# A change to a kernel

A Trainium2 kernel in raw Bass. Each change is traced through the code before it is run; then its result is given, and at the end why.

## The inputs

From the reference program:

~~~python
D_MODEL = 2048
BATCH = 1
SEQ = 256
DEPTH = 1
MEM_LEN = 256
RWKV_HEADS = 16
RWKV_HEAD_DIM = 64
RWKV_WIDTH = RWKV_HEADS * RWKV_HEAD_DIM
ATT_Q_HEADS = 16
ATT_KV_HEADS = 4
ATT_HEAD_DIM = 64
ATT_WIDTH = ATT_Q_HEADS * ATT_HEAD_DIM
ATT_KV_WIDTH = ATT_KV_HEADS * ATT_HEAD_DIM
MIX_WIDTH = RWKV_WIDTH + ATT_WIDTH
WINDOW = 128
BLOCK = 128
DECAY_RANK = 96
ICLR_RANK = 96
VRES_RANK = 64
GATE_RANK = 256
GN_EPS = 64e-5
RWKV_COLS = 3 * RWKV_WIDTH + 2 * DECAY_RANK + 2 * ICLR_RANK + GATE_RANK
IN_COLS = RWKV_COLS + ATT_WIDTH + 2 * ATT_KV_WIDTH
N_BUCKETS = 32
MAX_DISTANCE = 128
XATT_HEADS = 4
XATT_HEAD_DIM = 128
XATT_WIDTH = XATT_HEADS * XATT_HEAD_DIM
N_GROUPS = 4
EXPERTS_PER_GROUP = 8
TOP_K = 2
D_EXPERT = 512
EPS = 1e-6
NEG_INF = -1e30
kernel_name = "hymba_rwkv7_swa_hmoe_encoder"
~~~

The reference program's inputs, by name, type and shape:

~~~text
x: float32 [1, 256, 2048]
mem: float32 [1, 256, 2048]
w_in: float32 [1, 2048, 5248]
shift_prev: float32 [1, 3712]
shift_next: float32 [1, 3712]
decay_w0: float32 [1, 2, 1024]
decay_w2: float32 [1, 2, 96, 1024]
iclr_a0: float32 [1, 2, 1024]
iclr_a2: float32 [1, 2, 96, 1024]
gate_w2: float32 [1, 256, 1024]
vres_v0: float32 [0, 1024]
vres_w1: float32 [0, 1024, 64]
vres_w2: float32 [0, 64, 1024]
k_k: float32 [1, 1024]
k_a: float32 [1, 1024]
r_k: float32 [1, 1024]
ln_x_gain: float32 [1, 1024]
ln_x_bias: float32 [1, 1024]
att_sink: float32 [1, 16]
att_out_gain: float32 [1, 1024]
rel_bias_table: float32 [32, 16]
w_out: float32 [1, 2048, 2048]
norm_mix: float32 [1, 2048]
norm_xatt: float32 [1, 2048]
mem_norm: float32 [1, 2048]
xatt_wq: float32 [1, 2048, 512]
xatt_wk: float32 [1, 2048, 512]
xatt_wv: float32 [1, 2048, 512]
xatt_wo: float32 [1, 512, 2048]
norm_moe: float32 [1, 2048]
router_coarse_w: float32 [1, 2048, 4]
router_coarse_b: float32 [1, 4]
router_fine_w: float32 [1, 2048, 32]
router_fine_b: float32 [1, 4, 8]
expert_w_gate: float32 [1, 4, 8, 2048, 512]
expert_w_up: float32 [1, 4, 8, 2048, 512]
expert_w_down: float32 [1, 4, 8, 512, 2048]
final_norm: float32 [2048]
~~~

## The kernel

This version passes the check below. Parts that the changes do not touch are left out, as marked.

~~~python
import math
from contextlib import ExitStack
import numpy as np
import concourse.bass as bass
from concourse import mybir
F32 = mybir.dt.float32
I32 = mybir.dt.int32
ALU = mybir.AluOpType
ACT = mybir.ActivationFunctionType
AX = mybir.AxisListType
ds = bass.ds
P = 128
D, T, TB = 2048, 256, 2
# ... lines 14 to 22 left out
NE, NG, EPG, F = 32, 4, 8, 512
# ... lines 24 to 29 left out
ID, BO, MK, SM, SU, ON, IO, TV, LT, HB, TH, IC = 0, 128, 256, 512, 768, 896, 1024, 1088, 1092, 1156, 1157, 1161
# ... lines 31 to 71 left out
        self.before = self.base + self.n
# ... lines 73 to 80 left out
def encoder(nc, a, out):
    with ExitStack() as ctx:
        def sb(name, shape, dt=F32):
            return ctx.enter_context(nc.sbuf_tensor(name, shape, dt))
        def sem(name):
            return ctx.enter_context(nc.semaphore(name))
        ring = sb("ring", [P, 3, SLOT])
        wide = sb("wide", [P, SLOT])
        hnT = wide[:, 0:SLOT // 2].rearrange("p (c t) -> p c t", t=T)
        tokA = sb("tokA", [P, TB, D])
        rest = sb("rest", [P, 40 * T])
        rkv = rest[:, 0:24 * T].rearrange("p (c t) -> p c t", t=T)
        aa = rest[:, 24 * T:40 * T].rearrange("p (z c t) -> p z c t", z=2, t=T)
        sw = wide[:, SLOT // 2:SLOT].rearrange("p (z c t) -> p z c t", z=2, t=T)
        gg = sb("gg", [P, CT, T])
        tmp = sb("tmp", [P, 2064])
        cst = sb("cst_sb", [P, NCST])
        prm = sb("prm", [P, 208])
        dprm = sb("dprm", [P, 40])
        st = sb("st", [P, 64])
        exps = sb("exps", [P, 32])
        warm = sb("warm", [P, 1])[:]
        ps = ctx.enter_context(nc.psum_tensor("ps", [P, 8, 512], F32))
        ident = cst[:, ID:ID + P]
        tokB = sw[:].rearrange("p z c t -> p z (c t)")
        ringf = ring[:].rearrange("p s n -> p (s n)")
        tokAf = tokA[:].rearrange("p b d -> p (b d)")
        rkvf = rest[:, 0:24 * T]
        def slot_k(s, n=F):
            return ring[:, s, 0:KD * n].rearrange("p (k n) -> p k n", n=n)
        def slot_d(s):
            return ring[:, s, :].rearrange("p (k n) -> p k n", n=D)
        dw2 = rkvf[0:DR, 0:2048].rearrange("p (z c) -> p z c", z=2)
        aw2 = rkvf[0:DR, 2048:4096].rearrange("p (z c) -> p z c", z=2)
        gw2 = rkvf[:, 4096:6144].rearrange("p (k c) -> p k c", k=2)
# ... lines 116 to 122 stand in the diff
        late = ring[:, 2, :]
        bias = late[:, 0:4 * BAND].rearrange("p (i e j) -> p i e j", i=2, e=2)
        prob = late[:, 1536:2560].rearrange("p (i e j) -> p i e j", i=2, e=2)
        probT = late[:, 2560:3584].rearrange("p (i e b q) -> p i e b q", i=2, e=2, b=2)
        yaT = hnT[:, CT:KD, :]
        Vtok = hnT[:, 0:CT, :].rearrange("p c t -> p (c t)").rearrange("p (b n) -> p b n", b=2)
        relw = late[0:AH, 3584:4096]
        bucket = late[0:32, 4096:4608]
        band = late[0:AH, 4608:5120]
        relT = late[0:32, 5120:5136]
        negm = late[:, 5136:5168].rearrange("p (b h) -> p b h", b=2)
        den = late[:, 5168:5200].rearrange("p (b h) -> p b h", b=2)
        skt = late[:, 5200:5232].rearrange("p (b h) -> p b h", b=2)
        sinkb = late[:, 5232:5248]
        yajunk = late[:, 0:2048].rearrange("p (b c) -> p b c", b=2)
        ya = late[:, 5632:7680].rearrange("p (b c) -> p b c", b=2)
        sht_late = late[:, 7680:8192].rearrange("p (i t) -> p i t", t=T)
        early = ring[:, 1, :]
        GG = early[:, 0:2048].rearrange("p (g e i m t) -> p g e i m t", g=4, e=2, i=2, m=2)
        GB, GK = GG[:, :, :, 0], GG[:, :, :, 1]
        XB = early[:, 2048:3072].rearrange("p (g e n) -> p g e n", g=4, e=2)
        X = early[:, 3072:4096].rearrange("p (g m e n) -> p g m e n", g=4, m=2, e=2)
        PRN = [early[:, o:o + 1536].rearrange("p (g e k n) -> p g e k n", g=4, e=2, k=3) for o in (4096, 5632)]
        TT = early[:, 7168:7424].rearrange("p (g n) -> p g n", g=4)
        AR = late[:, 0:1024].rearrange("p (z m t) -> p z m t", z=2, m=2)
        BT = late[:, 1024:1536].rearrange("p (z t) -> p z t", z=2)
        KT = late[:, 1536:2048].rearrange("p (z t) -> p z t", z=2)
        BKh = late[:, 2048:3072].rearrange("p (m z t) -> p m z t", m=2, z=2)
        NB = late[:, 3072:4608].rearrange("p (g n) -> p g n", g=4)
        SS = late[:, 5120:5376].rearrange("p (z i n) -> p z i n", z=2, i=2)
        RH = late[:, 7680:8192].rearrange("p (g t) -> p g t", g=4)
        nrm_ = tmp[:, 0:5 * T].rearrange("p (i t) -> p i t", t=T)
        Yp, DEV, VAR, DSQ, BNS = (nrm_[:, i] for i in range(5))
        ew = tokAf[:, 0:4096].rearrange("p (i t) -> p i t", t=T)
        (KKR, SQ, CS0, CS1, Q0, Q1, QA, E_R0, E_B0, E_A0, E_R1, E_B1, E_A1, KD0, KD1, BON) = range(16)
# ... lines 158 to 216 left out
        gathered h_out landed_b up_rest dn_lo dn_hi out_done zeroed prm_tr prm_ok dve_chain dve_chain2 act_chain
        sq_done var_done std_done rw_nrm rw_vare rw_std hn_done hn_tr hn_ev_a hn_ev_v tile_mm tile_ev tile_sh lora_act
        lora_mm lora_ev v_tr v_ev rel_mm rel_ok sc_mm sc_sum sc_max pr_done pt_tr pt_ev o_mm ya_done ya_sq ya_hn
# ... lines 220 to 224 left out
        S = {n: sem(n) for n in names}
        PLACE = (ring[:, 2, :], ring[:, 0, :], rest[:, 0:SLOT], ring[:, 1, :])
# ... lines 227 to 234 left out
        def rows(eng, part, done="par_in"):
# ... lines 236 to 244 left out
            eng.wait_ge(S["zeroed"], 1)
# ... lines 246 to 248 left out
        def _(sp):
# ... lines 250 to 253 left out
            for n in range(19):
                s = where[n]
                src, w = stream[n]
                dst = slot_d(s) if w == D else slot_k(s, w)
# ... lines 258 to 266 left out
                if n in (3, 4):
                    for j in range(4):
                        d = dst[:, :, P * j:P * j + P].rearrange("p k (e n) -> p k e n", e=2)
# ... lines 270 to 272 left out
                else:
                    sp.dma_start(dst, src).then_inc(landed[s], 16)
            def gate_up(m, name, e):
                sp.dma_start(PLACE[m % 4], a[name][ds(e, 1)].rearrange("o (p k) n -> p (o k n)", p=P)).then_inc(PLACE_SEM[m % 4], 16)
            def down(m, e):
                dst = PLACE[m % 4].rearrange("p (h x) -> p h x", h=2)
                src = a["wd"][ds(e, 1)].rearrange("o (h p c) n -> p (o h) (c n)", h=2, p=P)
                sp.dma_start(dst, src).then_inc(PLACE_SEM[m % 4], 16)
# ... lines 281 to 284 left out
            def quad(q, j0, begins=False, ends=False):
                for r in range(4):
# ... lines 287 to 294 left out
                    elif ends and r == 3:
                        for h, done in ((0, PLACE_SEM[2]), (1, S["up_rest"])):
                            c = slice(SLOT // 2 * h, SLOT // 2 * h + SLOT // 2)
# ... lines 298 to 301 left out
                    if ends and r == 3:
                        last = a["wd"][NE - 1].rearrange("(h p c) n -> p h c n", h=2, p=P)
                        for n, h, done in ((0, 0, PLACE_SEM[3]), (0, 1, S["dn_lo"]), (1, 0, S["dn_hi"]), (1, 1, S["dn_hi"])):
                            c = slice(D // 2 * n, D // 2 * n + D // 2)
# ... lines 306 to 314 left out
            for q in range(4):
                dst = PLACE[3].rearrange("p (k q n) -> p k q n", q=4, n=F)[:, :, q]
                src = a["wg"][1].rearrange("(p k q) n -> p k q n", p=P, q=4)[:, :, q]
                sp.wait_ge(S["xw_mm"], 2 * q + 2)
                sp.dma_start(dst, src).then_inc(S["gate_rest"] if q < 3 else PLACE_SEM[3], 16)
# ... lines 320 to 328 left out
            for part, k0, k1 in ((1, 0, 4), (2, 4, 8), (3, 8, KD - KA)):
                c = slice(F * k0, F * k1)
# ... lines 331 to 337 left out
                    sp.wait_ge(S["m_up"], 2)
                sp.dma_start(in_d(1)[:, k, :], rows_[:, k // 2, k % 2, :]).then_inc(S["dn_lo"] if k < 3 else PLACE_SEM[1], 16)
            for n in range(2):
                c = slice(D // 2 * n, D // 2 * n + D // 2)
                src = a["wg"][2].rearrange("(p k r) n -> p k (r n)", p=P, r=D // F)
                sp.wait_ge(S["m_dn"], 2 + n)
                sp.dma_start(in_d(2)[:, :, c], src[:, :, c]).then_inc(S["gate_rest"] if n == 0 else PLACE_SEM[2], 16)
            sp.wait_ge(S["m_gate"], 3)
            gate_up(7, "wu", 2)
            sp.wait_ge(S["m_up"], 3)
            down(8, 2)
            sp.wait_ge(S["m_dn"], 5)
            gate_up(9, "wg", 3)
            sp.wait_ge(S["m_gate"], 4)
            gate_up(10, "wu", 3)
            sp.wait_ge(S["m_up"], 4)
            down(11, 3)
            with sp.Fori(1, NE // 4 - 1) as q:
                quad(q, 4 * q)
            quad(NE // 4 - 1, NE - 4, ends=True)
            with sp.If(blocks > 1):
                with sp.Fori(1, blocks) as b:
                    quad(0, b * NE, begins=True)
                    with sp.Fori(1, NE // 4 - 1) as q:
                        quad(q, b * NE + 4 * q)
                    quad(NE // 4 - 1, b * NE + (NE - 4), ends=True)
            ov = out.rearrange("(b p) d -> p b d", p=P)
            for b in range(TB):
                for n, done in ((0, "fin_a"), (1, "fin_o")):
                    q = slice(D // 2 * n, D // 2 * n + D // 2)
                    sp.wait_ge(S[done], 2 * b + 2)
                    sp.dma_start(ov[:, b, q], tokA[:, b, q]).then_inc(S["out_done"], 16)
            sp.wait_ge(S["out_done"], 16 * 4)
        @block.gpsimd
        def _(pool):
            pool.memset(warm, 1.0)
# ... lines 374 to 383 stand in the diff
            pool.dma_start(sinkb, bass.AP(tensor=a["att_sink"].tensor, offset=0, ap=[[0, P], [1, AH]])).then_inc(S["rel_in"], 16)
            pool.wait_ge(S["rel_ok"], 1)
            pool.dma_start(wrel.ap(), relw).then_inc(S["wrel_out"], 16)
            pool.wait_ge(S["wrel_out"], 16)
            for jq in range(8):
                if jq >= 2:
                    pool.wait_ge(S["sc_sum"], 2 * jq - 2)
                toep = bass.AP(tensor=wrel, offset=512 * (8 * (jq // 4) + jq % 4), ap=[[1, P], [4 * 512, 2], [1, BAND]])
                pool.dma_start(bias[:, jq % 2], toep).then_inc(S[f"bias_in{jq % 2}"], 16)
            pool.wait_ge(S["ya_done"], 18)
            pool.wait_ge(S["ya_sq"], 3)
            pool.memset(late[:, 3072:5632], 0.0).then_inc(S["zeroed"], 1)
            eye = cst[:, IC:IC + CH].unsqueeze(1).broadcast_to([P, 2, CH])
            for n in range(4 * CT):
                pool.wait_ge(S["rw_mask"], n + 1)
                pool.tensor_tensor(PRN[1][:, n % 4, :, 1, :], GB[:, n % 4, :, 0, :], eye, ALU.add).then_inc(S["rw_r1"], 1)
            pool.wait_ge(S["rw_tte"], 4 * CT)
            pool.dma_start(tokA[:], a["x"].rearrange("(b p) d -> p b d", p=P)).then_inc(S["x2_in"], 16)
            pool.dma_start(memtok, a["mem"].rearrange("(b p) d -> p b d", p=P)).then_inc(S["mem_in"], 16)
            pool.wait_ge(S["hn_tr"], 16)
            pool.dma_start(gain_fin, bass.AP(tensor=a["final_norm"].tensor, offset=0, ap=[[0, P], [1, D]])).then_inc(S["gain_in"], 16)
            pool.dma_start(wr[:, :, 0:NG], a["wc"].rearrange("(k p) n -> p k n", p=P)).then_inc(S["route_in"], 16)
            pool.dma_start(wr[:, :, NG:NR], a["wf"].rearrange("(k p) n -> p k n", p=P)).then_inc(S["route_in"], 16)
            pool.dma_start(gain_moe, a["norm_moe"].rearrange("(p k) -> p k", p=P)).then_inc(S["route_in"], 16)
            pool.dma_start(rb[:, 0:NG], bass.AP(tensor=a["bc"].tensor, offset=0, ap=[[0, P], [1, NG]])).then_inc(S["route_in"], 16)
            pool.dma_start(rb[:, NG:NR], bass.AP(tensor=a["bf"].tensor, offset=0, ap=[[0, P], [1, NE]])).then_inc(S["route_in"], 16)
            for n in range(8):
                q, b = n // 2, n % 2
                pool.wait_ge(S["xw_add"], n + 1)
                pool.tensor_copy(tokB[:, b, :].rearrange("p (k q) -> p k q", k=KD)[:, :, 32 * q:32 * q + 32],
                                 tokA[:, b, F * q:F * q + F].rearrange("p (q k) -> p k q", k=KD)).then_inc(S["r_rows"], 1)
            pool.wait_ge(S["r_mm"], 1)
            pool.memset(xg, 0.0).then_inc(S["zeroed"], 1)
            pool.wait_ge(S["zeroed"], 5)
            pool.wait_ge(S["h_out"], 16 * TB)
            def gather():
                pool.indirect_dma_start(xg, None, h_dram.ap(), bass.IndirectOffsetOnAxis(sidx[:, 0:1], 0),
                                        bounds_check=T - 1, oob_is_err=False).then_inc(S["gathered"], 16)
            pool.wait_ge(S["r_cnt"], 1)
            pool.wait_ge(S["m_tr"], 1)
            gather()
            pool.wait_ge(S["r_cntv"], 1)
            blocks = pool.value_load(nblk[0:1, 0:1], min_val=1, max_val=T // CAP)
            with pool.Fori(0, blocks) as b:
                with pool.Fori(0, NE // 2) as d:
                    duo = b * (NE // 2) + d
                    pool.wait_ge(S["gathered"], 16 * duo + 16)
                    pool.sem_inc(S["pool_step"], 1)
                    pool.wait_ge(S["r_cnt"], duo + 2)
                    pool.wait_ge(S["m_tr"], 4 * duo + 5)
                    pool.sem_inc(S["pool_step"], 1)
                    gather()
            pool.wait_ge(S["gathered"], blocks * (8 * NE) + 16)
        def stat(n, k):
            return st[:, n * 6 + 2 * k:n * 6 + 2 * k + 2]
        LORA_BANKS = ((2, 3, 4), (5, 6, 7))
        NORMS = [(tokA, tokB, tokB, hnT, P_MIX), (memtok, tokB, memtok, memT, P_MEM),
                 (tokA, tokB, tokB, hnT, P_XATT)]
        S_BANK = (4, 0)
        WO_BANK, TR_BANK = (0, 1, 2, 3, 4, 5, 0, 1), (0, 1, 2, 3, 4, 5, 2, 3)
        @block.scalar
        def _(act):
            ac = Chain(act, S["act_chain"])
            A = nc.scalar.activation
            act.dma_start(cst[:], a["cst"]).then_inc(S["cst_in"], 16)
            rows(act, 0)
            A(warm, warm, ACT.Sqrt)
            def squares(n, ready, value):
                src, junk = NORMS[n][0], NORMS[n][1]
                act.wait_ge(ready, value)
                for b in range(TB):
                    A(junk[:, b, :], src[:, b, :], ACT.Square, accum_out=stat(n, 0)[:, b:b + 1]).then_inc(S["sq_done"], 1)
            def std(n, turn_):
                act.wait_ge(S["var_done"], turn_)
                A(stat(n, 2), stat(n, 1), ACT.Sqrt).then_inc(S["std_done"], 1)
            def turned(n):
                dst, g = NORMS[n][3], NORMS[n][4]
                for k in range(2, KD, 4):
                    act.wait_ge(S["hn_tr"], KD // 2 * n + k // 2 + 1)
                    for c in (k, k + 1):
                        src = ps[:, k // 2, T * (c % 2):T * (c % 2) + T]
                        ins = A(dst[:, c, :], src, ACT.Copy, scale=prm[:, g + c:g + c + 1])
                    ins.then_inc(S["hn_ev_a"], 1)
            for b in range(TB):
                act.wait_ge(S[f"x_in{b}"], 16)
                A(tokB[:, b, :], tokA[:, b, :], ACT.Square, accum_out=stat(0, 0)[:, b:b + 1]).then_inc(S["sq_done"], 1)
                act.wait_ge(S["first_var"], b + 1)
                A(stat(0, 2)[:, b:b + 1], stat(0, 1)[:, b:b + 1], ACT.Sqrt).then_inc(S["first_std"], 1)
            act.wait_ge(S["prm_ok"], 1)
            turned(0)
            def tile_raw(m, n, rows_):
                act.wait_ge(S["tile_mm"], m + 1)
                if n >= 2:
                    act.wait_ge(S["tile_sh"], n - 1)
                A(raw[0:rows_, n % 2, 1:T + 1], ps[0:rows_, m % 2, 0:T], ACT.Copy).then_inc(S["tile_ev"], 1)
            def lora_out(c):
                act.wait_ge(S["lora_mm"], c + 1)
                b0, b1, b2 = LORA_BANKS[c % 2]
                for z in range(2):
                    A(sw[:, z, c, :], ps[:, b0, T * z:T * z + T], ACT.Sigmoid, bias=prm[:, P_W0 + 8 * z + c:P_W0 + 8 * z + c + 1])
                    A(aa[:, z, c, :], ps[:, b1, T * z:T * z + T], ACT.Sigmoid, bias=prm[:, P_A0 + 8 * z + c:P_A0 + 8 * z + c + 1])
                A(gg[:, c, :], ps[:, b2, 0:T], ACT.Copy).then_inc(S["lora_ev"], 1)
            act.wait_ge(S["zeroed"], 2)
            for m in range(6):
                tile_raw(m, m, DR if m < 4 else P)
            act.wait_ge(S["tile_sh"], 6)
            A(lact[0:DR, 0:2, :], lact[0:DR, 0:2, :], ACT.Tanh).then_inc(S["lora_act"], 1)
            A(lact[:, 4:6, :], lact[:, 4:6, :], ACT.Sigmoid).then_inc(S["lora_act"], 1)
            act.wait_ge(S["zeroed"], 3)
            for m in range(6, 18):
# ... lines 494 to 501 stand in the diff
                    A(qT[:, m - 10, :], src, ACT.Copy).then_inc(S["tile_ev"], 1)
                if m > 10:
                    lora_out(m - 11)
            lora_out(CT - 1)
            def pt_out(i):
# ... lines 507 to 513 stand in the diff
                for e in range(2):
                    h = 8 * (jq // 4) + jq % 4 + 4 * e
                    ins = A(prob[:, i % 2, e, :], prob[:, i % 2, e, :], ACT.Exp, bias=negm[:, qb, h:h + 1],
                            accum_out=den[:, qb, h:h + 1])
                ins.then_inc(S["pr_done"], 1)
            gam = exps[:, 0:8]
            def exponential(p, n, now=False):
                if n == 0:
                    act.wait_ge(S["rw_q"], p + 1)
                if n == 3 and not now:
                    act.wait_ge(S["rw_gnow"], p)
                if n == 4 and not now:
                    act.wait_ge(S["rw_prep"], p)
                if n in (3, 7):
                    q = slice(0, 3) if n == 3 else slice(5, 8)
                    A(gam[:, q], exps[:, 16:19] if n == 3 else exps[:, 28:31], ACT.Exp, scale=-C0).then_inc(S["rw_exp"], 1)
                elif n < 8:
                    to, of, sign = ((E_R0, Q0, -1), (E_B0, Q0, 1), (E_A0, QA, -1), None, (E_R1, Q1, -1), (E_B1, Q1, 1), (E_A1, CS1, 1))[n]
                    A(ew[:, to], ew[:, of], ACT.Exp, scale=sign * C0)
            def key_norm(p):
                act.wait_ge(S["rw_n2e"], p + 1)
                A(ew[:, SQ], ew[:, SQ], ACT.Sqrt).then_inc(S["rw_nrm"], 1)
            def head_std(p):
                act.wait_ge(S["rw_vare"], p + 1)
                A(VAR, VAR, ACT.Sqrt).then_inc(S["rw_std"], 1)
            for j in range(24):
                tile_raw(18 + j, 6 + j, P)
                if 1 <= j <= 16:
                    pt_out(j - 1)
                if j < 16:
                    exp_scores(j)
                if j == 17:
                    act.wait_ge(S["sc_sum"], 17)
                    A(skt, skt, ACT.Exp).then_inc(S["ya_sq"], 1)
                if j == 18:
                    act.wait_ge(S["ya_done"], 18)
                    for b in range(TB):
                        A(yajunk[:, b, :], ya[:, b, :], ACT.Square, accum_out=stat(4, 0)[:, b:b + 1]).then_inc(S["ya_sq"], 1)
                if j == 20:
                    for n in range(8):
                        exponential(0, n, now=True)
                    std(4, 1)
                if j == 21:
                    key_norm(0)
            for c in range(CT):
                act.wait_ge(S["ya_tr"], c // 2 * 2 + 2)
                A(yaT[:, c, :], ps[:, 2 + c // 2, T * (c % 2):T * (c % 2) + T], ACT.Copy,
                  scale=prm[:, P_AG + c:P_AG + c + 1]).then_inc(S["ya_ev"], 1)
            def pair_(p, first, last, next_):
                if first:
                    act.wait_ge(S["zeroed"], 4)
                    for n in range(8):
                        exponential(1, n)
                if not last:
                    A(warm, warm, ACT.Sqrt)
                for g in range(4):
                    act.wait_ge(S["rw_x0"], 4 * p + g + 1)
                    A(XB[:, g], ps[:, 2 * g:2 * g + 2, 0:P], ACT.Copy)
                    A(NB[:, g], ps[:, 2 * g, P:F], ACT.Copy).then_inc(S["rw_x0ev"], 1)
                for n in range(24):
                    l, g = n // 4, n % 4
                    if n == 7:
                        continue
                    act.wait_ge(S["rw_pt"], 24 * p + n + 1)
                    k = (slice(0, 3, 2), slice(0, 3), slice(0, 3), slice(0, 3), slice(1, 3), slice(1, 2))[l]
                    got = ps[:, 2 * g:2 * g + 2, 0:3 * CH].rearrange("p e (k n) -> p e k n", k=3)
                    A(PRN[(l + 1) % 2][:, g, :, k], got[:, :, k], ACT.Copy).then_inc(S["rw_pte"], 1)
                    if n == 9:
                        if not first:
                            head_std(p - 1)
                        if not last:
                            key_norm(p + 1)
                for g in range(4):
                    act.wait_ge(S["rw_xf"], 4 * p + g + 1)
                    A(X[:, g].rearrange("p m e n -> p e m n"), ps[:, 2 * g:2 * g + 2, 0:P].rearrange("p e (m n) -> p e m n", m=2),
                      ACT.Copy).then_inc(S["rw_xe"], 1)
                if next_:
                    A(warm, warm, ACT.Exp)
                    act.wait_ge(S["rw_tte"], 4 * p + 1)
                    for n in range(3):
                        exponential(p + 2, n)
                for i in range(3):
                    for z in range(2):
                        act.wait_ge(S["rw_s"], 6 * p + 2 * i + z + 1)
                        A(SS[:, z, i % 2, :], ps[:, S_BANK[i % 2] + 2 * z, T:T + CH], ACT.Copy).then_inc(S["rw_se"], 1)
                if next_:
                    for n in range(3, 8):
                        exponential(p + 2, n)
            pair_(0, True, False, True)
            with act.Fori(0, CT - 3) as i:
# ... lines 604 to 612 left out
            for f in range(4):
                act.wait_ge(S["xk_mm"], f + 1)
                A(kxT[:, f, :], ps[:, f, 0:T], ACT.Copy).then_inc(S["xk_ev"], 1)
            for b in range(TB):
                act.wait_ge(S["xk_mm"], 5 + b)
                A(vx[:, b, :], ps[:, 4 + b, :], ACT.Copy).then_inc(S["xk_ev"], 1)
            turned(2)
            def queries(f):
                act.wait_ge(S["xk_mm"], 7 + f)
                A(qxT[:, f, :], ps[:, f % 2, 0:T], ACT.Copy).then_inc(S["xk_ev"], 1)
            def exp_head(h):
                act.wait_ge(S["xs_max"], h + 1)
                for b in range(TB):
                    k = 2 * h + b
                    A(xp[:, h, b, :], ps[:, 2 + h % 2, T * b:T * b + T], ACT.Exp, bias=exps[:, 8 + k:9 + k], scale=XD ** -0.5,
                      accum_out=exps[:, 16 + k:17 + k]).then_inc(S["xs_exp"], 1)
            def head_turned(h):
                act.wait_ge(S["xs_tr"], h + 1)
                A(xpT[:, h].rearrange("p b t -> p (b t)"), ps[:, 4 + h % 2, :], ACT.Copy).then_inc(S["xs_trev"], 1)
            def head_out(h):
                act.wait_ge(S["xo_mm"], h + 1)
                A(oT[:, h, :], ps[:, 6 + h % 2, 0:T], ACT.Copy).then_inc(S["xo_ev"], 1)
# ... lines 635 to 652 left out
            def rows_turned(n, c0=0):
# ... lines 654 to 656 left out
                A(hnT[:, k:k + 4 - c0, P * b:P * b + P], src, ACT.Copy).then_inc(S["r_ev"], 1)
# ... lines 658 to 675 left out
            with act.Fori(0, blocks) as b:
# ... lines 677 to 679 left out
                def table(d):
                    duo = b * (NE // 2) + d
                    act.wait_ge(S["r_tab"], duo + 1)
                    for e in range(2):
                        for h in range(2):
                            ins = A(tab[CAP * h:CAP * h + CAP, ds(2 * d + e, 1)].rearrange("p o v -> p (o v)"),
                                    ps[CAP * e:CAP * e + CAP, 6, 3 * e:3 * e + 3], ACT.Copy)
                    ins.then_inc(S["r_tabok"], 1)
                def turned_rows(j, duo):
                    act.wait_ge(S["r_oht"], duo + 1)
                    act.wait_ge(S["comb"], 4 * j + 4)
                    for e in range(2):
                        for h in range(2):
                            ins = A(OHT[CAP * h:CAP * h + CAP, e], ps[CAP * e:CAP * e + CAP, 7, 0:T], ACT.Copy)
                    ins.then_inc(S["r_ohtok"], 1)
                def job(d, i, first=False, last=False):
# ... lines 696 to 709 left out
                    A(ysb[:, 0:F], ps[:, 4, :], ACT.Copy).then_inc(S["m_ya"], 1)
                    if last:
# ... lines 712 to 717 left out
                        A(ysb[:, F:2 * F], ps[:, 5, :], ACT.Copy).then_inc(S["m_yv"], 1)
# ... lines 719 to 738 left out
            for t in range(TB):
                for h in range(2):
                    A(fin_part(t, h, 0), gained[:, t, F * h:F * h + F], ACT.Copy, scale=stat(5, 2)[:, t:t + 1]).then_inc(S["fin_a"], 1)
        @block.vector
        def _(dve):
# ... lines 744 to 750 left out
            def normed(n):
                src, _, dst, _, _ = NORMS[n]
                dve.wait_ge(S["sq_done"], 2 * n + 2)
                rstd(n, D, EPS, n + 1)
                for b in range(TB):
                    ins = V.tensor_scalar(dst[:, b, :], src[:, b, :], stat(n, 2)[:, b:b + 1], None, ALU.mult)
                    if b == 0:
                        dc.add(ins)
                    else:
                        ins.then_inc(S["hn_done"], 1)
            vals = rt[:, 516:708].rearrange("p (b e v) -> p b e v", b=2, e=NE)
            def block_rstd(n, b, turn_):
                one = slice(b, b + 1)
# ... lines 764 to 766 left out
            def turned(n):
                dst, g = NORMS[n][3], NORMS[n][4]
                for k in range(0, KD, 4):
                    dve.wait_ge(S["hn_tr"], KD // 2 * n + k // 2 + 1)
                    for c in (k, k + 1):
                        src = ps[:, k // 2, T * (c % 2):T * (c % 2) + T]
                        ins = V.tensor_scalar(dst[:, c, :], src, prm[:, g + c:g + c + 1], None, ALU.mult)
                    ins.then_inc(S["hn_ev_v"], 1)
            for b in range(TB):
                one = slice(b, b + 1)
                dve.wait_ge(S["sq_done"], b + 1)
                V.tensor_scalar(stat(0, 1)[:, one], stat(0, 0)[:, one], 1.0 / D, EPS, ALU.mult, ALU.add).then_inc(S["first_var"], 1)
                dve.wait_ge(S["first_std"], b + 1)
                dc.link(V.reciprocal(stat(0, 2)[:, one], stat(0, 2)[:, one]))
                V.tensor_scalar(tokB[:, b, :], tokA[:, b, :], stat(0, 2)[:, one], None, ALU.mult).then_inc(S[("first_hn", "hn_done")[b]], 1)
                if b == 0:
                    dve.wait_ge(S["prm_tr"], 1)
                    V.tensor_copy(prm[:, 0:208], ps[:, 7, 0:208]).then_inc(S["prm_ok"], 1)
            dve.wait_ge(S["prm_ok"], 1)
            turned(0)
            dc.link(V.tensor_tensor(dprm[:, 0:30], prm[:, P_SP:P_SP + 30], prm[:, P_SN:P_SN + 30], ALU.add))
            dc.link(V.tensor_scalar(dprm[:, 0:30], dprm[:, 0:30], -1.0, 1.0, ALU.mult, ALU.add))
            dc.link(V.tensor_scalar(dprm[:, 30:38], prm[:, P_KA:P_KA + 8], -1.0, 1.0, ALU.mult, ALU.add))
            def shift(m, n, dst, col, rows_, scratch):
                dve.wait_ge(S["tile_ev"], m + 1)
                r, o = raw[0:rows_, n % 2], scratch[0:rows_, n % 2]
                dc.link(V.tensor_scalar(o, r[:, 1:T + 1], dprm[0:rows_, col:col + 1], None, ALU.mult))
                dc.link(V.scalar_tensor_tensor(o, r[:, 0:T], prm[0:rows_, P_SP + col:P_SP + col + 1], o, ALU.mult, ALU.add))
                V.scalar_tensor_tensor(dst, r[:, 2:T + 2], prm[0:rows_, P_SN + col:P_SN + col + 1], o, ALU.mult, ALU.add).then_inc(S["tile_sh"], 1)
            dve.wait_ge(S["hn_done"], 1)
            for m in range(6):
                rows_ = DR if m < 4 else P
                shift(m, m, lact[0:rows_, m, :], 24 + m, rows_, sht)
            dve.wait_ge(S["rel_mm"], 1)
            V.tensor_tensor(relw, ps[0:AH, 2, :], band, ALU.add).then_inc(S["rel_ok"], 1)
            def o_out(i):
                jq, qb = i // 2, i % 2
# ... lines 804 to 810 stand in the diff
                hs = slice(h, h + 5, 4)
                if qb == 0:
                    dve.wait_ge(S[f"bias_in{jq % 2}"], 16 * (jq // 2 + 1))
                dve.wait_ge(S["sc_mm"], i + 1)
                if i >= 2:
                    dve.wait_ge(S["pt_tr"], i - 1)
# ... lines 817 to 823 stand in the diff
                dc.link(V.tensor_tensor(negm[:, qb, hs], negm[:, qb, hs], sinkb[:, hs], ALU.max))
                V.tensor_scalar(negm[:, qb, hs], negm[:, qb, hs], -1.0, None, ALU.mult).then_inc(S["sc_max"], 1)
            def projected(j):
                shift(18 + j, 6 + j, rkv[:, j, :], j, P, sht if j < 17 else sht_late)
            dve.wait_ge(S["lora_ev"], CT)
            dve.wait_ge(S["rel_in"], 64)
            for j in range(18):
                projected(j)
                if j >= 2:
                    o_out(j - 2)
                if j < 16:
                    biased(j)
            dve.wait_ge(S["sc_max"], 16)
            V.tensor_tensor(skt, negm, sinkb.unsqueeze(1).broadcast_to([P, 2, AH]), ALU.add).then_inc(S["sc_sum"], 1)
            projected(18)
            dve.wait_ge(S["ya_sq"], 1)
            dc.link(V.tensor_tensor(den, den, skt, ALU.add))
            dc.link(V.reciprocal(den, den))
            dve.wait_ge(S["ya_done"], 16)
            for b in range(TB):
                y4 = ya[:, b, :].rearrange("p (h n) -> p h n", n=64)
                V.tensor_tensor(y4, y4, den[:, b, :].unsqueeze(2).broadcast_to([P, AH, 64]), ALU.mult).then_inc(S["ya_done"], 1)
            gam, gam_now = exps[:, 0:8], exps[:, 8:16]
            th = exps[:, 20:28]
            def of(base, p):
                return prm[:, ds(p + base, 1)]
            def tile_of(arr, p):
                return arr[:, ds(p, 1), :].rearrange("p o t -> p (o t)")
            def halves(f):
                for e in range(2):
                    f(e, slice(CH * e, CH * e + CH))
            def keys(p):
                dc.link(V.tensor_scalar(ew[:, KKR], tile_of(rkv, p + 8), of(P_KK, p), None, ALU.mult))
                V.tensor_tensor(ew[:, SQ], ew[:, KKR], ew[:, KKR], ALU.mult).then_inc(S["rw_sq"], 1)
            def sums(p, z):
                dc.add(V.tensor_tensor_scan(ew[:, CS0 + z], cst[:, SM:SM + T], tile_of(sw[:, z], p), 0.0, ALU.mult, ALU.add))
# ... lines 860 to 863 left out
            def about():
# ... lines 865 to 869 left out
                dc.add(V.tensor_tensor(exps[:, 16:19], th[:, 0:3], th[:, 1:4], ALU.add))
                dc.add(V.tensor_tensor(exps[:, 28:31], th[:, 4:7], th[:, 5:8], ALU.add))
# ... lines 872 to 1062 left out
            for n in range(8):
                b, q = n % 2, slice(F * (n // 2), F * (n // 2) + F)
# ... lines 1065 to 1069 left out
            for h in range(XH):
                dve.wait_ge(S["xs_mm"], h + 1)
                m_ = exps[:, 8 + 2 * h:10 + 2 * h]
# ... lines 1073 to 1075 left out
                dn = exps[:, 16 + 2 * h:18 + 2 * h]
# ... lines 1077 to 1096 left out
            for n in range(8):
                b, q = n % 2, slice(F * (n // 2), F * (n // 2) + F)
# ... lines 1099 to 1292 left out
        def _(pe):
            mm = nc.tensor.matmul
            tr = nc.tensor.transpose
# ... lines 1296 to 1298 left out
            for i in range(2):
                ins = tr(ps[:, 7, P * i:P * i + P], praw[:, i, :], ident)
            ins.then_inc(S["prm_tr"], 1)
            def turn(n):
                src = NORMS[n][2]
                for k in range(KD):
                    for b in range(TB):
                        o = T * (k % 2) + P * b
                        ins = tr(ps[:, k // 2, o:o + P], src[:, b, P * k:P * k + P], ident)
# ... lines 1308 to 1312 left out
            for b in range(TB):
                pe.wait_ge(S[("first_hn", "hn_done")[b]], 1)
                for k in range(KD):
                    o = T * (k % 2) + P * b
                    ins = tr(ps[:, k // 2, o:o + P], tokB[:, b, P * k:P * k + P], ident)
# ... lines 1318 to 1321 left out
            def tile(m, w):
                rows_ = w(0)
                if m >= 2:
                    pe.wait_ge(S["tile_ev"], m - 1)
# ... lines 1326 to 1335 left out
            def lora_up(c):
# ... lines 1337 to 1343 left out
                q = slice(P * c, P * c + P)
                for z in range(2):
                    mm(ps[:, b0, T * z:T * z + T], dw2[:, z, q], lact[0:DR, z, :], start=True, stop=True)
                    mm(ps[:, b1, T * z:T * z + T], aw2[:, z, q], lact[0:DR, 2 + z, :], start=True, stop=True)
                for k in range(2):
                    ins = mm(ps[:, b2, 0:T], gw2[:, k, q], lact[:, 4 + k, :], start=k == 0, stop=k == 1)
                ins.then_inc(S["lora_mm"], 1)
            landing(0)
            for m in range(4):
                tile(m, cols(0, 384, DR * m, DR))
            leave(0, 4)
            landing(1)
            for m in range(4, 6):
                tile(m, cols(1, 256, P * (m - 4), P))
            leave(1, 6)
            landing(2)
            for m in range(6, 8):
                tile(m, cols(2, F, P * (m - 6), P))
            for b in range(TB):
                pe.wait_ge(S["tile_ev"], 7 + b)
                for k in range(KD):
                    ins = mm(ps[:, b, 0:T], hnT[:, k, P * b:P * b + P], slot_k(2)[:, k, T:2 * T], start=k == 0, stop=k == KD - 1)
                ins.then_inc(S["tile_mm"], 1)
            leave(2, 10)
            for i in range(CT):
                n = 3 + i // 4
                if i % 4 == 0:
                    landing(n)
                tile(10 + i, cols(where[n], F, P * (i % 4), P))
                if i % 4 == 3:
                    leave(where[n], 11 + i)
                if i == 0:
                    pe.wait_ge(S["rel_in"], 64)
                    mm(ps[0:AH, 2, :], relT, bucket, start=True, stop=True).then_inc(S["rel_mm"], 1)
                else:
                    lora_up(i - 1)
            lora_up(CT - 1)
            def scores(i):
# ... lines 1382 to 1405 stand in the diff
            for j in range(24):
                n = 5 + j // 4
                if j % 4 == 0:
                    landing(n)
                tile(18 + j, cols(where[n], F, P * (j % 4), P))
                if j % 4 == 3:
                    leave(where[n], 19 + j)
                if j == 0:
                    pe.wait_ge(S["lora_ev"], CT)
                if 2 <= j <= 17:
                    values(j - 2)
                if 1 <= j <= 16:
                    turn_p(j - 1)
                if j < 16:
                    scores(j)
                if j == 20:
                    pe.wait_ge(S["rw_sq"], 1)
                    mm(ps[:, 7, 0:T], ones2, ew[:, SQ], start=True, stop=True).then_inc(S["rw_n2"], 1)
                if j == 22:
                    pe.wait_ge(S["rw_bonus_in"], 1)
                    mm(ps[:, 7, 0:T], ones2, ew[:, BON], start=True, stop=True).then_inc(S["rw_bon"], 1)
            pe.wait_ge(S["ya_done"], 18)
            pe.wait_ge(S["ya_hn"], 2)
            for c in range(CT):
                for b in range(TB):
                    o = T * (c % 2) + P * b
                    ins = tr(ps[:, 2 + c // 2, o:o + P], ya[:, b, P * c:P * c + P], ident)
                ins.then_inc(S["ya_tr"], 1)
            def v_turn(n):
                b = n % 2
                if n < 2:
                    pe.wait_ge(S["rw_prep"], 1)
                else:
                    pe.wait_ge(S["v_ev"], n - 1)
                    pe.wait_ge(S["tile_sh"], 30)
                for c in range(4):
                    ins = tr(ps[:, 6 + b, P * c:P * c + P], rkv[:, 16 + 4 * (n // 2) + c, P * b:P * b + P], ident)
# ... lines 1443 to 1445 left out
            def half_of(c):
                return slice(CH * c, CH * c + CH)
            def pair_(p, first, last):
                pe.wait_ge(S["rw_prep"], p + 1)
                for g in range(4):
                    z, b = g // 2, g % 2
                    if g == 0 and first:
                        pe.wait_ge(S["tile_ev"], 42)
# ... lines 1454 to 1461 left out
                    for i, keys_ in enumerate((BT, KT)):
                        for c in range(2):
                            t = slice(P * b + CH * c, P * b + CH * c + CH)
# ... lines 1465 to 1478 left out
                def turned_keys(g):
                    z, b = g // 2, g % 2
                    pe.wait_ge(S["rw_v0"], 4 * p + g + 1)
                    for e, r, q, o in tiles():
                        f, t = half_of(e), P * b + CH * r
                        ins = mm(ps[o, 2 * g + e, CH:P], AR[f, z, 0, t:t + CH], ident[f, f], start=True, stop=True)
                    ins.then_inc(S["rw_x0"], 1)
                for g in range(4):
                    z, b = g // 2, g % 2
                    pe.wait_ge(S["rw_mask"], 4 * p + g + 1)
                    for e, r, q, _ in tiles():
                        mm(ps[q, 2 * g, P + CH * e:P + CH * e + CH], GB[q, g, e, 0, :], ident[q, q], start=True, stop=True)
                    for e, r, q, o in tiles():
                        mm(ps[o, 2 * g + e, 0:CH], GK[q, g, e, 0, :], value(q, b, e), start=True, stop=True)
                    for m in range(2):
                        ins = tr(ps[:, 2 * g, T + P * m:T + P * m + P], BKh[:, m, z, P * b:P * b + P], ident)
# ... lines 1495 to 1498 left out
                for n in range(24):
# ... lines 1500 to 1524 left out
                    for e, r, q, o in tiles():
                        ins = mm(ps[o, 2 * g + e, CH:P], ident[q, q], src[q, g, e, 1, :], start=False, stop=True)
# ... lines 1527 to 1629 left out
            pe.wait_ge(S["hn_done"], 2)
# ... lines 1631 to 1651 left out
            pe.wait_ge(S["hn_done"], 3)
# ... lines 1653 to 1662 left out
            def head_turn(h):
# ... lines 1664 to 1666 left out
                for m in range(TB):
                    for b in range(TB):
                        o = T * m + P * b
                        ins = tr(ps[:, 4 + h % 2, o:o + P], xp[:, h, b, P * m:P * m + P], ident)
# ... lines 1671 to 1695 left out
            def attended(n, heads=range(XH)):
                b, q = n % 2, slice(F * (n // 2), F * (n // 2) + F)
# ... lines 1698 to 1703 left out
            def row_turn(n):
# ... lines 1705 to 1710 left out
                for i in range(4):
                    o = F * (n // 2) + P * i
                    bank = TR_BANK[n] + (n == 7 and i >= 2)
                    ins = tr(ps[:, bank, P * i:P * i + P], tokA[:, b, o:o + P], ident)
# ... lines 1715 to 1768 left out
            def turn(duo, i):
# ... lines 1770 to 1772 left out
                for k in range(4 * i, 4 * i + 4):
                    ins = tr(ps[:, 2 + i % 2, P * (k % 4):P * (k % 4) + P], xg[:, P * k:P * k + P], ident)
# ... lines 1775 to 1793 left out
            def combine(i, q, banks):
                n, t = q // 2, q % 2
                for h in range(2):
                    rows_ = slice(CAP * h, CAP * h + CAP)
# ... lines 1798 to 1815 left out
            with pe.Fori(0, blocks) as b:
                def job(quad, r, first=False, last=False):
# ... lines 1818 to 1865 left out
                    if i == 0:
                        pe.wait_ge(S["r_cnt"], duo + 1)
                        for t in range(TB):
                            ins = tr(ps[:, 7, P * t:P * t + P], OH[:, t].rearrange("p e c -> p (e c)"), ident)
# ... lines 1870 to 1878 left out
                    for c in range(2):
                        ins = tr(ps[:, 6, P * c:P * c + P], hg[:, c:T:2], ident)
# ... lines 1881 to 1950 left out
~~~

## The check

Each version is built for the chip and then run in the instruction-level simulator with its race detector on. The run must end, and the outputs must be finite and agree with the reference within bounds. A version can fail by a data race, a semaphore race, a deadlock, NaN or inf, wrong values, a read of memory that it has not written, or a refusal by the build. The simulator fills memory that was never written with NaN and refuses most reads of bytes that still belong to an earlier tile.

## Change 1, to the kernel above

~~~diff
--- before.py
+++ after.py
@@ -116,7 +116,7 @@
         lact = tmp[:, 0:1536].rearrange("p (i t) -> p i t", t=T)
         raw = tmp[:, 1536:2052].rearrange("p (i t) -> p i t", t=T + 2)
         qT = tokAf[:, 0:2048].rearrange("p (i t) -> p i t", t=T)
-        kx = tokAf[:, 2048:3072].rearrange("p (g e t) -> p g e t", g=2, e=2)
+        kx = tokAf[:, 2048:2560].rearrange("p (g t) -> p g t", g=2)
         vtok = tokAf[:, 3072:3584].rearrange("p (b n) -> p b n", b=2)
         sht = tokAf[:, 3584:4096].rearrange("p (i t) -> p i t", t=T)
         praw = ring[:, 2, 0:256].rearrange("p (i n) -> p i n", i=2)
@@ -374,10 +374,8 @@
             pool.memset(praw[:, :, :], 0.0).then_inc(S["zeroed"], 1)
             pool.memset(raw[:, :, 0:1], 0.0)
             pool.memset(raw[:, :, T + 1:T + 2], 0.0).then_inc(S["zeroed"], 1)
-            pool.memset(exps[:, 0:8], 0.0)
+            pool.memset(exps[:, 0:8], 0.0).then_inc(S["zeroed"], 1)
             rows(pool, 2, "par_in_pool")
-            pool.wait_ge(S["hn_done"], 1)
-            pool.memset(tokAf[:, 2048:3072], 0.0).then_inc(S["zeroed"], 1)
             pool.wait_ge(used[2], 1)
             for dst, src in ((bucket, a["bucket"]), (relT, a["rel_bias_table"]), (band, a["band"])):
                 pool.dma_start(dst, src).then_inc(S["rel_in"], 16)
@@ -494,8 +492,7 @@
                 act.wait_ge(S["tile_mm"], m + 1)
                 src = ps[:, m % 2, 0:T]
                 if m < 8:
-                    A(kx[0:64, m - 6, 0, :], src[0:64], ACT.Copy)
-                    A(kx[64:128, m - 6, 1, :], src[64:128], ACT.Copy).then_inc(S["tile_ev"], 1)
+                    A(kx[:, m - 6, :], src, ACT.Copy).then_inc(S["tile_ev"], 1)
                 elif m < 10:
                     A(vtok[:, m - 8, :], src, ACT.Copy).then_inc(S["tile_ev"], 1)
                 else:
@@ -507,7 +504,7 @@
                 act.wait_ge(S["pt_tr"], i + 1)
                 if i >= 2:
                     act.wait_ge(S["o_mm"], i - 1)
-                A(probT[:, i % 2].rearrange("p e b q -> p (e b q)"), ps[:, 6 + i % 2, :], ACT.Copy).then_inc(S["pt_ev"], 1)
+                A(probT[:, i % 2].rearrange("p e b q -> p (e b q)"), ps[:, 7, :], ACT.Copy).then_inc(S["pt_ev"], 1)
             def exp_scores(i):
                 jq, qb = i // 2, i % 2
                 act.wait_ge(S["sc_max"], i + 1)
@@ -804,7 +801,7 @@
                 h = 8 * (jq // 4) + jq % 4
                 dve.wait_ge(S["o_mm"], i + 1)
                 dst = ya[:, qb, :].rearrange("p (h n) -> p h n", n=64)[:, h:h + 5:4, :]
-                V.tensor_copy(dst, ps[:, 2 + i % 2, 0:P].rearrange("p (e n) -> p e n", e=2)).then_inc(S["ya_done"], 1)
+                V.tensor_copy(dst, ps[:, 2, 0:P].rearrange("p (e n) -> p e n", e=2)).then_inc(S["ya_done"], 1)
             def biased(i):
                 jq, qb = i // 2, i % 2
                 h = 8 * (jq // 4) + jq % 4
@@ -817,7 +814,7 @@
                 pr = prob[:, i % 2]
                 last = BAND - 1 - (P if qb == 0 else 0)
                 keys = slice(last, last - T if last >= T else None, -1)
-                V.scalar_tensor_tensor(pr, ps[:, 4 + i % 2, :].rearrange("p (e j) -> p e j", e=2), 0.125,
+                V.scalar_tensor_tensor(pr, ps[:, 3 + 2 * (i % 2):5 + 2 * (i % 2), 0:T], 0.125,
                                        bias[:, jq % 2, :, keys], ALU.mult, ALU.add).then_inc(S["sc_sum"], 1)
                 dve.wait_ge(S["sc_sum"], i + 1)
                 dc.link(V.tensor_reduce(negm[:, qb, hs], pr, AX.X, ALU.max))
@@ -1382,24 +1379,27 @@
                 jq, qb = i // 2, i % 2
                 if i >= 2:
                     pe.wait_ge(S["sc_sum"], i - 1)
-                mm(ps[:, 4 + i % 2, :], qT[:, jq, P * qb:P * qb + P], kx[:, jq // 4].rearrange("p e t -> p (e t)"), start=True, stop=True).then_inc(S["sc_mm"], 1)
+                for e in range(2):
+                    q = slice(64 * e, 64 * e + 64)
+                    ins = mm(ps[:, 3 + 2 * (i % 2) + e, 0:T], qT[q, jq, P * qb:P * qb + P], kx[q, jq // 4, :], start=True, stop=True)
+                ins.then_inc(S["sc_mm"], 1)
             def turn_p(i):
                 pe.wait_ge(S["pr_done"], i + 1)
-                if i >= 2:
-                    pe.wait_ge(S["pt_ev"], i - 1)
+                if i >= 1:
+                    pe.wait_ge(S["pt_ev"], i)
                 for e in range(2):
                     for b in range(TB):
                         o = P * (2 * e + b)
-                        ins = tr(ps[:, 6 + i % 2, o:o + P], prob[:, i % 2, e, P * b:P * b + P], ident)
+                        ins = tr(ps[:, 7, o:o + P], prob[:, i % 2, e, P * b:P * b + P], ident)
                 ins.then_inc(S["pt_tr"], 1)
             def values(i):
                 G = i // 8
                 pe.wait_ge(S["pt_ev"], i + 1)
-                if i >= 2:
-                    pe.wait_ge(S["ya_done"], i - 1)
+                if i >= 1:
+                    pe.wait_ge(S["ya_done"], i)
                 for e in range(2):
                     for b in range(TB):
-                        ins = mm(ps[:, 2 + i % 2, 64 * e:64 * e + 64], probT[:, i % 2, e, b, :],
+                        ins = mm(ps[:, 2, 64 * e:64 * e + 64], probT[:, i % 2, e, b, :],
                                  vtok[:, b, 64 * (2 * G + e):64 * (2 * G + e) + 64], start=b == 0, stop=b == 1)
                 ins.then_inc(S["o_mm"], 1)
             ones2 = cst[:, BO:BO + P]
~~~

### Trace

1. Hunks in order.
 - `kx` shrinks from `[P, g, e, t]` over tokAf 2048:3072 to `[P, g, t]` over 2048:2560.
 - Pool: the `exps[:, 0:8]` memset now increments `zeroed`. The `hn_done` wait and the zeroing of tokAf 2048:3072 go.
 - ACT: one full-height copy per k tile into `kx`, with one `tile_ev`.
 - ACT `pt_out`: reads bank 7 always (was 6/7).
 - DVE `o_out`: reads bank 2 always (was 2/3).
 - DVE `biased`: reads banks 3,4 or 5,6, columns 0:T (was one bank, 4 or 5).
 - PE `scores`: two K=64 matmuls into two banks. `turn_p`: bank 7, waits `pt_ev` ≥ i. `values`: bank 2, waits `ya_done` ≥ i.

2. Do the `zeroed` totals still match their waits? Pool order is now praw → 1, raw column T+1 → 2, exps → 3, late → 4, xg → 5. The printed waits are 1 (`rows`), 2 and 3 (ACT before m = 0 and m = 6), 4 (`pair_`) and 5 (Pool). The numbers agree, and each printed increment comes from Pool in program order. Increment 3 can now land before ACT's wait for 2, but then 1 and 2 have been made by the same queue, which the Trainium skill's PSUM page calls strict FIFO. No printed wait can be met by a substitute increment.

3. The removed `pool.wait_ge(S["hn_done"], 1)` ordered DVE's read of tokA block 1 before the zeroing, and through `zeroed` ≥ 3 before ACT's write of `kx`. Is ACT's write at m = 6 still after that read? DVE's `V.tensor_scalar(tokB[:, 1, :], tokA[:, 1, :], ...)` increments `hn_done`. PE does `pe.wait_ge(S[("first_hn", "hn_done")[b]], 1)` with b = 1 before its second set of transposes, and runs `tile(6, ...)` later in its stream. ACT waits `tile_mm` ≥ 7 before the copy. The chain DVE → PE → ACT closes it. ACT's own Square of tokA precedes `sq_done`, which DVE waited on.
 What else did Pool's wait hold back? The next Pool action is `pool.wait_ge(used[2], 1)`, signalled around `leave(2, 10)`, which PE reaches well after its `hn_done` wait. The body of `leave` is left out, but its position after tiles 6 to 9 is printed.

4. Is any byte of the new `kx` unwritten when read? m = 6 writes `kx[:, 0, :]` and m = 7 writes `kx[:, 1, :]`, each 128 × 256. `scores` reads rows 0:64 or 64:128 of group `jq // 4` (0 or 1). Everything read is written. Columns 2560:3072 have no named user left, and `vtok` starts at 3072. The writes are ordered before PE's reads by `tile_ev` and later by `lora_ev` ≥ CT, which ACT signals after all of these copies.

5. Values: formerly head e used K=128 with the other half of `kx` zero, so only rows 64e:64e+64 contributed. Now those rows alone are multiplied, `qT[q, jq, ...]` against `kx[q, jq // 4, :]`. Same sum, N = 256, output [128, 256] fp32, 1 KiB in one bank. Operands start at partitions 0 or 64 on both sides, a legal row tile.

6. Two row tiles may run at once, and the Trainium skill's PSUM page says different row tiles may not write one bank together. i = 0: e = 0 → bank 3, e = 1 → bank 4. i = 1: 5 and 6. i = 15: 5 and 6. The banks always differ. Only the second matmul increments `sc_mm`; is the first then finished? The skill's TensorE page states matmuls complete in program order, including across row tiles, so one increment on the last is sound.

7. DVE's input `ps[:, 3 + 2 * (i % 2):5 + 2 * (i % 2), 0:T]` is [P, 2, 256], matching `pr` and `bias[:, jq % 2, :, keys]` (qb = 0: 255 down to 0; qb = 1: 383 down to 128). One PSUM input and one SBUF input. Partition stays in dim 0. Bank reuse: `scores(2)` waits `sc_sum` ≥ 1, the completion of `biased(0)` reading banks 3,4; `scores(15)` waits ≥ 14, which is `biased(13)` on 5,6.

8. Bank 7. `turn_p(0)` has no evacuation wait, and earlier LORA use of bank 7 is drained by `pe.wait_ge(S["lora_ev"], CT)` at j = 0. `turn_p(1)` waits `pt_ev` ≥ 1, so ACT's `pt_out(0)` has read the bank; `turn_p(15)` waits ≥ 15. Next user: the j = 20 matmul into bank 7, after `values(15)` at j = 17 waited `pt_ev` ≥ 16.

9. Bank 2. `values(1)` waits `ya_done` ≥ 1, meaning `o_out(0)` has read it; `values(15)` waits ≥ 15. `values(0)` follows the `lora_ev` wait. Do the two groups in one bank spoil each other through the first-matmul clear? e = 0 finishes both b steps before e = 1 starts, and clearing touches bits, not data.

10. Can the tighter waits form a cycle? At trip j: PE runs tile, `values(j-2)`, `turn_p(j-1)`, `scores(j)`. ACT runs `tile_raw`, `pt_out(j-1)`, `exp_scores(j)`. DVE runs `projected(j)`, `o_out(j-2)`, `biased(j)`.
 - Trip 3: `values(1)` needs `o_out(0)`, DVE trip 2. That needs `projected(2)` (ACT `tile_raw(20)`, PE tile at trip 2) and `o_mm` ≥ 1 from PE trip 2. It also follows `biased(1)`, which needs `scores(1)` from trip 1. All earlier than PE trip 3.
 - Trip 9: `values(7)` needs `o_out(6)` at DVE trip 8; its `o_mm` ≥ 7 is `values(6)`, PE trip 8.
 - `turn_p(8)` needs `pt_ev` ≥ 8, from `pt_out(7)` at ACT trip 8, needing `turn_p(7)` at PE trip 8. Its `pr_done` ≥ 9 wait already implies this, since ACT runs `pt_out(7)` before `exp_scores(8)`.
 - Trip 17: `values(15)` needs `o_out(14)`, DVE trip 16, fed by `values(14)` at PE trip 16. No cycle.

11. Are banks 3 to 6 safe for later users? `ya_tr` writes banks 2 to 5 after `ya_done` ≥ 18, which DVE signals after all `biased` and `o_out` calls. `v_turn` uses banks 6 and 7 after `rw_prep`, past that same point in PE's stream. `probT` and `prob` keep their two slots with their `o_mm` and `pt_tr` waits.

12. Weighing: no fault was found. The riskiest new access is ACT's `kx` write over tokA with the Pool `hn_done` wait gone; PE's own `hn_done` wait followed by `tile_mm` closes it. Next is the pair of row-tiled score matmuls, closed by separate banks. The forecast is a pass, with the remaining doubt on the omitted lines.

Verdict before the run: it passes the check (chance of passing: 92 in 100).

### Result

The version passed the check. It also gave the right result on a Trainium2 chip.

## Why change 1 passed

A near version failed with a data race:

~~~text
RaceCondition: Single-core race (core 0)
WRITE(exps) without proper synchronization with prior op WRITE(exps) which is Pool instruction #9, but this WRITE is only synchronized with Pool instructions through #8.
Prior Instruction I-485 :  PL Memset out=[dt.float32@exps_set:[[32, 128], [1, 8]]] mode=Const constant=0 
Current Instruction I-958 : ACT Activation out=[dt.float32@exps_set:[[32, 128], [1, 3]]] in=[dt.float32@exps_set+16:[[32, 128], [1, 3]], 0, -0.6065306597126334, 0] func=ActivationFunctionType.Exp  update:S[rw_exp]++1
~~~

From that version to this one:

~~~diff
--- before.py
+++ after.py
@@ -375,5 +375,5 @@
             pool.memset(raw[:, :, 0:1], 0.0)
             pool.memset(raw[:, :, T + 1:T + 2], 0.0).then_inc(S["zeroed"], 1)
-            pool.memset(exps[:, 0:8], 0.0)
+            pool.memset(exps[:, 0:8], 0.0).then_inc(S["zeroed"], 1)
             rows(pool, 2, "par_in_pool")
             pool.wait_ge(used[2], 1)
@@ -413,5 +413,5 @@
             pool.wait_ge(S["r_mm"], 1)
             pool.memset(xg, 0.0).then_inc(S["zeroed"], 1)
-            pool.wait_ge(S["zeroed"], 4)
+            pool.wait_ge(S["zeroed"], 5)
             pool.wait_ge(S["h_out"], 16 * TB)
             def gather():
@@ -488,4 +488,5 @@
             A(lact[0:DR, 0:2, :], lact[0:DR, 0:2, :], ACT.Tanh).then_inc(S["lora_act"], 1)
             A(lact[:, 4:6, :], lact[:, 4:6, :], ACT.Sigmoid).then_inc(S["lora_act"], 1)
+            act.wait_ge(S["zeroed"], 3)
             for m in range(6, 18):
                 act.wait_ge(S["tile_mm"], m + 1)
@@ -558,5 +559,5 @@
             def pair_(p, first, last, next_):
                 if first:
-                    act.wait_ge(S["zeroed"], 3)
+                    act.wait_ge(S["zeroed"], 4)
                     for n in range(8):
                         exponential(1, n)
~~~

The easiest thing to break was `exps[:, 0:8]`. Pool zeroes it, and ACT later writes `gam = exps[:, 0:8]`. In the kernel before the change, that memset had no increment. It was covered by the later Pool memset of `tokAf[:, 2048:3072]`, which raised `zeroed` to 3. The change deletes that memset, so the increment moves: `pool.memset(exps[:, 0:8], 0.0).then_inc(S["zeroed"], 1)`. ACT's retained `act.wait_ge(S["zeroed"], 3)` before `for m in range(6, 18)` then covers the zeroing.

The near version had neither that increment nor that wait. Its last `zeroed` increment before the `late` memset came from the raw-column memset. This fits "only synchronized with Pool instructions through #8", with the exps memset being #9. The racing Exp reads three columns at `exps+16` and writes the first three columns of `exps`, which is `exponential` with n == 3. The call is likely `exponential(0, n, now=True)` at j == 20. It precedes `pair_`, whose wait for 3 in the near version was met only by the `late` memset, later in Pool's stream.

The deciding rule fits the message: a write on another engine must be ordered after the earlier write, for example by a wait reaching the increment of the earlier write itself, of a later compute instruction on that queue, or of a later drain there.

The trace in hindsight. The forecast was right. Step 2 carries the deciding facts: exps raises `zeroed` to 3, and ACT waits for 3 before m = 6. It checked the totals and Pool's queue order, not which earlier write each wait covers. No step asked who writes `exps[:, 0:8]` next, and step 12 named `kx` as riskiest.

Step 4 is false in "Columns 2560:3072 have no named user left": `ew = tokAf[:, 0:4096]` covers them, and index 10 (`E_R1`) starts at 2560, index 11 (`E_B1`) at 2816. ACT's Exp writes both, so the removed zeroing is not missed there.

Step 3 rested partly on the left-out body of `leave`. The passes in simulator and on chip raise no objection to the `kx` write without Pool's `hn_done` wait, the two-bank score matmuls, or the tighter waits on banks 2 and 7.

To carry over. When a change deletes an instruction whose semaphore increment also covered earlier unsignalled writes on the same queue, list those writes and find the wait that now orders each against its next writer on another engine. Matching semaphore totals alone do not show this.
